# A change to a kernel

A Trainium2 kernel in Tile. Each change is traced through the code before it is run; then its result is given, and at the end why.

## The inputs

From the reference program:

~~~python
D_MODEL = 1024
BATCH = 1
SEQ = 1024
DEPTH = 1
DEC_BATCH = 8
DEC_SEQ = 4
PAST_LEN = 8192
PAGE_SIZE = 128
D_MIX = D_MODEL
D_POOL = D_MIX // 4
POOL_WINDOWS = (2, 4, 8, 16)
POOL_GROUPS = len(POOL_WINDOWS)
POOL_GC = D_POOL // POOL_GROUPS
POOL_PAST = max(POOL_WINDOWS) - 1
D_SCONV = (D_MIX - D_POOL) // 2
D_CCONV = D_MIX - D_POOL - D_SCONV
SCONV_K = 3
CCONV_K = 31
FFN_K = 3
D_FF = ((8 * D_MODEL // 3 + 127) // 128) * 128
D_IN = D_POOL + 3 * D_SCONV + 2 * D_CCONV
EPS = 1e-6
kernel_name = "hybrid_pool_shortconv_conformer_decoder_step"
_drawn_inputs = setup_inputs
def setup_inputs(seed: int = 0) -> dict:
    key = jax.random.key(seed)
    ks = iter(jax.random.split(key, 32))
    def nrm(shape, s):
        return jax.random.normal(next(ks), shape, jnp.float32) * s
    return {
        "x_prompt": nrm((BATCH, SEQ, D_MODEL), 1.0),
        "x_sample": nrm((DEC_BATCH, DEC_SEQ, D_MODEL), 1.0),
        "c_prompt": nrm((BATCH, D_MODEL), 1.0),
        "c_sample": nrm((DEC_BATCH, D_MODEL), 1.0),
        "state_pool": nrm((DEPTH, DEC_BATCH, POOL_PAST, D_POOL), 1.0),
        "state_sconv": nrm((DEPTH, DEC_BATCH, SCONV_K - 1, D_SCONV), 1.0),
        "state_cconv": nrm((DEPTH, DEC_BATCH, CCONV_K - 1, D_CCONV), 0.5),
        "state_ffn": nrm((DEPTH, DEC_BATCH, FFN_K - 1, 2 * D_FF), 1.0),
        "w_ada": nrm((DEPTH, D_MODEL, 6 * D_MODEL), 0.5 * D_MODEL ** -0.5),
        "b_ada": nrm((DEPTH, 6 * D_MODEL), 0.01),
        "g_mix_pre": 1.0 + nrm((DEPTH, D_MODEL), 0.05),
        "g_mix_post": 1.0 + nrm((DEPTH, D_MODEL), 0.05),
        "g_ffn_pre": 1.0 + nrm((DEPTH, D_MODEL), 0.05),
        "g_ffn_post": 1.0 + nrm((DEPTH, D_MODEL), 0.05),
        "w_in": nrm((DEPTH, D_MODEL, D_IN), D_MODEL ** -0.5),
        "pool_w": nrm((DEPTH, POOL_GROUPS, POOL_GC, POOL_GC), POOL_GC ** -0.5),
        "pool_scale": 1.0 + nrm((DEPTH, D_POOL), 0.1),
        "sconv_w": nrm((DEPTH, SCONV_K, D_SCONV), SCONV_K ** -0.5),
        "cconv_w": nrm((DEPTH, CCONV_K, D_CCONV), CCONV_K ** -0.5),
        "cconv_b": nrm((DEPTH, D_CCONV), 0.01),
        "cln_g": 1.0 + nrm((DEPTH, D_CCONV), 0.05),
        "cln_b": nrm((DEPTH, D_CCONV), 0.01),
        "w_out": nrm((DEPTH, D_MIX, D_MODEL), D_MIX ** -0.5),
        "w_up": nrm((DEPTH, D_MODEL, 2 * D_FF), D_MODEL ** -0.5),
        "ffn_conv_w": nrm((DEPTH, FFN_K, 2 * D_FF), FFN_K ** -0.5),
        "w_down": nrm((DEPTH, D_FF, D_MODEL), D_FF ** -0.5),
    }
def setup_inputs(seed=0):
    import zlib
    import numpy as np
    out = dict(_drawn_inputs(seed))
    spreads = {}
    factors = {'b_ada': 2.889,
     'g_mix_post': 3.58,
     'g_ffn_post': 3.922,
     'pool_scale': 3.739,
     'cconv_b': 8.0,
     'cln_g': 8.0,
     'cln_b': 60.472}
    for name, (base, spread) in spreads.items():
        noise = np.random.default_rng([zlib.crc32(name.encode()), seed]).standard_normal(out[name].shape)
        drawn = base * np.exp(spread * noise) if base else spread * noise
        out[name] = __import__('jax').numpy.asarray(drawn.astype(out[name].dtype))
    for name, factor in factors.items():
        out[name] = (out[name] * factor).astype(out[name].dtype)
    return out
~~~

## The kernel

This version passes the check below.

~~~python
from contextlib import ExitStack
import numpy as np
import concourse.bass as bass
import concourse.tile as tile
from concourse import mybir
from concourse.masks import make_identity
from concourse._compat import with_exitstack
F32 = mybir.dt.float32
F32R = mybir.dt.float32r
AF = mybir.ActivationFunctionType
ALU = mybir.AluOpType
PSUM = bass.MemoryType.PSUM
P = 128
D = 1024
KT = D // P
NPR = 1024
NS, ST = 8, 4
T = NPR + NS * ST
CW = T // 3
NT = 9
FF = 2816
FT = FF // P
EPS = 1e-6
M_POOL, M_HB, M_BG, M_CG, M_AC, M_BC = 0, 2, 5, 8, 11, 14
POOL_W = (2, 4, 8, 16)
PP, SP_, CP = 15, 2, 30
PAR_LAYOUT = [
    ("b1", 16), ("b2", 16), ("gpre1", 8), ("gpre2", 8), ("cw", 93), ("cb", 3),
    ("clg", 3), ("clb", 3), ("sw", 9), ("psc", 2), ("fw", 132), ("pfix", 32),
]
PAR_OFF = {}
_o = 0
for _n, _w in PAR_LAYOUT:
    PAR_OFF[_n] = (_o, _w)
    _o += _w
NPAR = _o
def tile_rows(i):
    return P if i < 8 else NS * ST
@with_exitstack
def body(ctx: ExitStack, tc: tile.TileContext, a, o):
    nc = tc.nc
    act, dve, pool, pe, sync = nc.scalar, nc.vector, nc.gpsimd, nc.tensor, nc.sync
    const = ctx.enter_context(tc.tile_pool(name="const", bufs=1))
    stream = ctx.enter_context(tc.tile_pool(name="stream", bufs=2))
    small = ctx.enter_context(tc.tile_pool(name="small", bufs=4))
    bd_cm = tc.tile_pool(name="bd", bufs=1, reuse_waits="tile")
    bd = bd_cm.__enter__()
    cT = const.tile([P, KT, 9], F32, name="cT")
    sync.dma_start(cT, a["cT"])
    par = const.tile([P, NPAR], F32, name="par")
    sync.dma_start(par, a["par"])
    def pr(name, i=None):
        off, w = PAR_OFF[name]
        return par[:, off:off + w] if i is None else par[:, off + i:off + i + 1]
    scT = const.tile([P, KT, 32], F32, name="scT")
    pool.memset(scT, 0.0)
    act.activation(scT[:, :, 0:9], cT, AF.Silu)
    ident = const.tile([P, P], F32, name="ident")
    make_identity(nc, ident)
    ones = const.tile([P, P], F32, name="ones")
    dve.memset(ones, 1.0 / 384.0)
    one1 = const.tile([P, P], F32, name="one1")
    dve.memset(one1, 1.0)
    nhalf = const.tile([P, 11], F32, name="nhalf")
    dve.memset(nhalf, -0.5)
    aT = [const.tile([P, KT, 9], F32, name=f"aT{i}") for i in range(2)]
    bT = [const.tile([P, KT, 9], F32, name=f"bT{i}") for i in range(2)]
    x1d = tc.dram_tile([T, D], F32, name="x1d")
    gd = tc.dram_tile([9, 2048], F32, name="gd")
    psB_cm = tc.tile_pool(name="psB", bufs=2, space=PSUM)
    psB = psB_cm.__enter__()
    psA_cm = tc.tile_pool(name="psA", bufs=2, space=PSUM, reuse_waits="tile")
    psA = psA_cm.__enter__()
    ctx.enter_context(tc.manual_schedule(engines={mybir.EngineType.PE}))
    def psa():
        return psA.tile([P, 3, 512], F32, name="psa")
    def psb():
        return psB.tile([P, 512], F32, name="psb")
    def split_stream(src, shape):
        raw = stream.tile([P, 1024], F32, name="raw")
        hi = stream.tile([P, 1024], F32R, name="whi")
        lo = stream.tile([P, 1024], F32R, name="wlo")
        if shape == 3:
            sync.dma_start(raw.rearrange("p (k m) -> p k m", m=P), src)
        else:
            sync.dma_start(raw, src)
        act.copy(hi, raw)
        dve.tensor_tensor(out=lo, in0=raw, in1=hi.bitcast(F32), op=ALU.subtract)
        if shape == 3:
            return hi.rearrange("p (k m) -> p k m", m=P), lo.rearrange("p (k m) -> p k m", m=P)
        return hi, lo
    def rstd_of(ss, rows, scale):
        ms = small.tile([P, 1], F32, name="ms")
        dve.tensor_scalar(out=ms[:rows], in0=ss[:rows], scalar1=scale, scalar2=EPS, op0=ALU.mult, op1=ALU.add)
        r = small.tile([P, 1], F32, name="rs")
        pool.tensor_tensor(out=r[:rows], in0=ms[:rows], in1=nhalf[:rows, 0:1], op=ALU.pow)
        return r
    def ada_chunk(wpool, blk, j):
        bname, gname = ("b1", "gpre1") if blk == 0 else ("b2", "gpre2")
        ch = wpool.tile([P, KT, 512], F32, name="adaw")
        sync.dma_start(ch, a["ada"][blk, j])
        ps = psb()
        for k in range(KT):
            for g in range(4):
                pe.matmul(ps[32 * g:32 * g + 32, 0:P], lhsT=scT[:, k, :], rhs=ch[:, k, g * P:(g + 1) * P],
                          start=(k == 0), stop=(k == KT - 1), tile_position=(0, 32 * g))
        ad = wpool.tile([P, P], F32, name="ad")
        act.copy(ad, ps[:, 0:P])
        pt = psb()
        pe.transpose(pt[:, 0:P], ad, ident)
        pv = pt[:, 0:P].rearrange("p (g r) -> p g r", r=32)
        off = PAR_OFF[bname][0]
        bias = par[:, off + 4 * j:off + 4 * j + 4].unsqueeze(2).broadcast_to([P, 4, 9])
        goff = PAR_OFF[gname][0]
        gb = par[:, goff + 2 * j:goff + 2 * j + 2].unsqueeze(2).broadcast_to([P, 2, 9])
        dve.tensor_tensor(out=bT[blk][:, 2 * j:2 * j + 2, :], in0=pv[:, 0:2, 0:9], in1=bias[:, 0:2], op=ALU.add)
        tmp = wpool.tile([P, 2, 9], F32, name="adt")
        dve.tensor_tensor(out=tmp, in0=pv[:, 2:4, 0:9], in1=bias[:, 2:4], op=ALU.add)
        dve.scalar_tensor_tensor(out=aT[blk][:, 2 * j:2 * j + 2, :], in0=tmp, scalar=1.0, in1=gb,
                                 op0=ALU.add, op1=ALU.mult)
    hh = bd.tile([P, KT, T], F32R, name="hh")
    hl = bd.tile([P, KT, T], F32R, name="hl")
    ya_cm = tc.tile_pool(name="ya", bufs=1, side="right")
    ya = ya_cm.__enter__()
    lnp_cm = tc.tile_pool(name="lnp", bufs=1, side="right")
    lnp = lnp_cm.__enter__()
    yb = ya.tile([P, KT, T], F32, name="yb")
    p0_cm = tc.tile_pool(name="p0", bufs=2)
    p0 = p0_cm.__enter__()
    for i in range(NT):
        rows = tile_rows(i)
        xt = p0.tile([P, D], F32, name="xt", bufs=3)
        sync.dma_start(xt[:rows], a["x"][i * P:i * P + rows, :])
        junk = p0.tile([P, D], F32, name="junk", bufs=1)
        ss = small.tile([P, 1], F32, name="ss")
        act.activation(junk[:rows], xt[:rows], AF.Square, accum_out=ss[:rows])
        r = rstd_of(ss, rows, 1.0 / D)
        xn = p0.tile([P, D], F32, name="xn")
        dve.tensor_scalar(out=xn[:rows], in0=xt[:rows], scalar1=r[:rows], scalar2=None, op0=ALU.mult)
        for q in range(2):
            pt = psb()
            pv = pt.rearrange("p (k n) -> p k n", n=P)[:, :, 0:rows]
            for kk in range(4):
                k = 4 * q + kk
                pe.transpose(pv[:, kk, :], xn[:rows, k * P:(k + 1) * P], ident[:rows, :rows])
            dst = yb[:, 4 * q:4 * q + 4, i * P:i * P + rows]
            if q == 0:
                act.copy(dst, pv)
            else:
                dve.tensor_copy(dst, pv)
    def make_h(j):
        for k in (2 * j, 2 * j + 1):
            dve.tensor_scalar(out=yb[:, k, 0:NPR], in0=yb[:, k, 0:NPR], scalar1=aT[0][:, k, 0:1],
                              scalar2=bT[0][:, k, 0:1], op0=ALU.mult, op1=ALU.add)
        sv = yb[:, 2 * j:2 * j + 2, NPR:T].rearrange("p k (s t) -> p k s t", t=ST)
        for op, m in ((ALU.mult, aT[0]), (ALU.add, bT[0])):
            mb = m[:, 2 * j:2 * j + 2, 1:9].unsqueeze(3).broadcast_to([P, 2, NS, ST])
            dve.tensor_tensor(out=sv, in0=sv, in1=mb, op=op)
        for k in (2 * j, 2 * j + 1):
            act.copy(hh[:, k, :], yb[:, k, :])
            dve.tensor_tensor(out=hl[:, k, :], in0=yb[:, k, :], in1=hh[:, k, :].bitcast(F32), op=ALU.subtract)
    def mm_k(ps, w, k, ah, al, cs=(0, 1, 2)):
        hi, lo = w
        for n, (wt, h) in enumerate(((hi, ah), (hi, al), (lo, ah))):
            for c in cs:
                pe.matmul(ps[:, c, 0:CW], lhsT=wt[:, k, :], rhs=h[:, k, c * CW:(c + 1) * CW],
                          start=(k == 0 and n == 0), stop=(k == KT - 1 and n == 2))
    ada_chunk(p0, 0, 0)
    make_h(0)
    w_b, w_a = split_stream(a["w_in"][M_BC], 3), split_stream(a["w_in"][M_AC], 3)
    ps_b, ps_a = psa(), psa()
    for j in range(1, 4):
        ada_chunk(p0, 0, j)
        make_h(j)
        for k in (2 * j - 2, 2 * j - 1):
            mm_k(ps_b, w_b, k, hh, hl)
            mm_k(ps_a, w_a, k, hh, hl)
    for ps, w in ((ps_b, w_b), (ps_a, w_a)):
        for k in (6, 7):
            mm_k(ps, w, k, hh, hl)
    p0_cm.__exit__(None, None, None)
    def flat(ps):
        return ps[:, :, 0:CW]
    def v3(t):
        return t.rearrange("p (c n) -> p c n", n=CW)
    def ps_parts(ps):
        return (ps[:, 0:2, 0:CW], ps[:, 2, 0:320], ps[:, 2, 320:CW].rearrange("p (s t) -> p s t", t=ST))
    def flat_parts(t):
        return (t[:, 0:704].rearrange("p (c n) -> p c n", n=CW), t[:, 704:NPR],
                t[:, NPR:T].rearrange("p (s t) -> p s t", t=ST))
    def ext_parts(e, past):
        w = past + ST
        return (e[:, past:past + 704].rearrange("p (c n) -> p c n", n=CW), e[:, past + 704:past + NPR],
                e[:, past + NPR:past + NPR + NS * w].rearrange("p (s w) -> p s w", w=w)[:, :, past:w])
    def ext_state(e, past):
        w = past + ST
        return e[:, past + NPR:past + NPR + NS * w].rearrange("p (s w) -> p s w", w=w)[:, :, 0:past]
    def ext_new(e, past):
        w = past + ST
        return e[:, NPR:NPR + 9 * w].rearrange("p (s w) -> p s w", w=w)[:, :, 0:past]
    def acc_parts(t):
        v = t[:, 1026:1026 + 48].rearrange("p (s w) -> p s w", w=6) if t.shape[1] >= 1074 else None
        return (t[:, 0:704].rearrange("p (c n) -> p c n", n=CW), t[:, 704:NPR], v[:, :, 0:ST])
    sq_rows = lnp.tile([P, CW], F32, name="row")
    rs_rows = lnp.tile([P, CW], F32, name="row2")
    def ln_mean():
        for c in range(3):
            yv = yb[:, 5:8, c * CW:(c + 1) * CW]
            pm = psb()
            for j in range(3):
                pe.matmul(pm[:, 0:CW], lhsT=ones, rhs=yv[:, j, :], start=(j == 0), stop=(j == 2))
            dve.tensor_tensor(out=yv, in0=yv, in1=pm[:, 0:CW].unsqueeze(1).broadcast_to([P, 3, CW]), op=ALU.subtract)
    def ln_var():
        pv = psb()
        for c in range(3):
            rw = slice(32 * c, 32 * c + 1)
            for j in range(3):
                sq = lnp.tile([P, CW], F32, name="sq", bufs=2)
                act.activation(sq, yb[:, 5 + j, c * CW:(c + 1) * CW], AF.Square)
                pe.matmul(pv[rw, 0:CW], lhsT=ones[:, 0:1], rhs=sq, start=(j == 0), stop=(j == 2), tile_position=(0, 32 * c))
        for c in range(3):
            rw = slice(32 * c, 32 * c + 1)
            act.copy(sq_rows[rw, :], pv[rw, 0:CW])
            vt = small.tile([32, 11], F32, name="vt")
            sync.dma_start(vt, sq_rows[rw, :])
            dve.tensor_scalar(out=vt, in0=vt, scalar1=EPS, scalar2=None, op0=ALU.add)
            rt = small.tile([32, 11], F32, name="rt")
            pool.tensor_tensor(out=rt, in0=vt, in1=nhalf[0:32, :], op=ALU.pow)
            sync.dma_start(rs_rows[rw, :], rt)
    def ln_apply():
        for c in range(3):
            yv = yb[:, 5:8, c * CW:(c + 1) * CW]
            rw = slice(32 * c, 32 * c + 1)
            pr_ = psb()
            pe.matmul(pr_[:, 0:CW], lhsT=one1[rw, :], rhs=rs_rows[rw, :], start=True, stop=True, tile_position=(32 * c, 0))
            dve.tensor_tensor(out=yv, in0=yv, in1=pr_[:, 0:CW].unsqueeze(1).broadcast_to([P, 3, CW]), op=ALU.mult)
            for j in range(3):
                act.activation(yv[:, j, :], yv[:, j, :], AF.Silu, scale=pr("clg", j), bias=pr("clb", j))
    man_cm = tc.manual_schedule(engines={mybir.EngineType.DVE, mybir.EngineType.Activation})
    man_cm.__enter__()
    with tc.tile_pool(name="p1", bufs=1, reuse_waits="tile") as p1:
        cext = []
        for t in range(3):
            e = p1.tile([P, NPR + 9 * (CP + ST)], F32, name=f"cext{t}")
            pool.memset(e[:, 0:CP], 0.0)
            sync.dma_start(ext_state(e, CP), a["st_cc"][t])
            cext.append(e)
        sst = p1.tile([P, 3, NS, SP_], F32, name="sst")
        sync.dma_start(sst, a["st_sc"])
        pw = p1.tile([P, 2, P], F32, name="pw")
        sync.dma_start(pw, a["pw"])
        nsc = p1.tile([P, 3, 9, SP_], F32, name="nsc")
        cscr = p1.tile([P, 992], F32, name="cscr")
        def w1056():
            return p1.tile([P, T], F32, name="w1056", bufs=3)
        def glu(t, ps_b, ps_a):
            sg = w1056()
            act.activation(v3(sg), flat(ps_b), AF.Sigmoid)
            yield
            for d, s, g in zip(ext_parts(cext[t], CP), ps_parts(ps_a), flat_parts(sg)):
                dve.tensor_tensor(out=d, in0=s, in1=g, op=ALU.mult)
            y, off = yb[:, 5 + t, :], PAR_OFF["cw"][0] + 31 * t
            act.activation(y[:, 0:NPR], cext[t][:, 0:NPR], AF.Identity, scale=par[:, off:off + 1], bias=pr("cb", t))
            sync.dma_start(o["n_cc"][t], ext_new(cext[t], CP))
            yield
        def conv31(t):
            e, y = cext[t], yb[:, 5 + t, :]
            off = PAR_OFF["cw"][0] + 31 * t
            ev = e[:, CP + NPR:CP + NPR + NS * 34].rearrange("p (s w) -> p s w", w=34)
            scr = cscr[:, 0:992].rearrange("p (s t k) -> p s t k", t=ST, k=31)
            wb = par[:, off:off + 31].unsqueeze(1).broadcast_to([P, NS, 31])
            for u in range(ST):
                dve.tensor_tensor(out=scr[:, :, u, :], in0=ev[:, :, u:u + 31], in1=wb, op=ALU.mult)
            yield
            ys = y[:, NPR:T]
            dve.tensor_reduce(out=ys.rearrange("p (s t) -> p s t", t=ST), in_=scr, op=ALU.add, axis=mybir.AxisListType.X)
            dve.tensor_scalar(out=ys, in0=ys, scalar1=pr("cb", t), scalar2=None, op0=ALU.add)
            yield
            for k in range(1, 31):
                dve.scalar_tensor_tensor(out=y[:, 0:NPR], in0=e[:, k:k + NPR], scalar=par[:, off + k:off + k + 1],
                                         in1=y[:, 0:NPR], op0=ALU.mult, op1=ALU.add)
                yield
        convs = []
        def fill(n):
            while n > 0 and convs:
                if next(convs[0], 0) == 0:
                    convs.pop(0)
                else:
                    n -= 1
        def pool_tile(p, ps):
            L = PP + NPR + NS * (PP + ST)
            u = p1.tile([P, L + ST], F32, name="pu")
            pool.memset(u[:, 0:PP], 0.0)
            sync.dma_start(ext_state(u, PP), a["st_p"][p])
            for d, s in zip(ext_parts(u, PP), ps_parts(ps)):
                act.copy(d, s)
            sync.dma_start(o["n_p"][p], ext_new(u, PP))
            A = p1.tile([P, L], F32, name="pA")
            B = p1.tile([P, L], F32, name="pB")
            fill(1)
            def dbl(dst, src, s, f, rows):
                dve.tensor_tensor(out=dst[rows, f:L], in0=src[rows, f:L], in1=src[rows, f - s:L - s], op=ALU.add)
            lo_, hi_ = slice(0, 64), slice(64, 128)
            allr = slice(0, 128)
            if p == 0:
                dbl(B, u, 1, 1, lo_)
                dbl(A, u, 1, 1, hi_)
                dbl(B, A, 2, 3, hi_)
                halves = ((lo_, B, 2), (hi_, B, 4))
            else:
                dbl(A, u, 1, 1, allr)
                dbl(B, A, 2, 3, allr)
                dbl(A, B, 4, 7, allr)
                dbl(B, A, 8, 15, hi_)
                halves = ((lo_, A, 8), (hi_, B, 16))
            pl = w1056()
            fo = PAR_OFF["pfix"][0] + 16 * p
            for rows, S, w in halves:
                dve.tensor_tensor(out=S[rows, PP:PP + 16], in0=S[rows, PP:PP + 16], in1=par[rows, fo:fo + 16], op=ALU.mult)
                dve.scalar_tensor_tensor(out=pl[rows, 0:NPR], in0=S[rows, PP:PP + NPR], scalar=1.0 / w,
                                         in1=u[rows, PP:PP + NPR], op0=ALU.mult, op1=ALU.subtract)
                dve.scalar_tensor_tensor(out=flat_parts(pl)[2][rows], in0=ext_parts(S, PP)[2][rows], scalar=1.0 / w,
                                         in1=ext_parts(u, PP)[2][rows], op0=ALU.mult, op1=ALU.subtract)
            def project():
                for c in range(3):
                    pp = psb()
                    pe.matmul(pp[:, 0:CW], lhsT=pw[:, p, :], rhs=pl[:, c * CW:(c + 1) * CW], start=True, stop=True)
                    act.activation(yb[:, p, c * CW:(c + 1) * CW], pp[:, 0:CW], AF.Copy, scale=pr("psc", p))
            return project
        def gates():
            g = psb()
            for c in range(4):
                ch = p1.tile([P, 2, 2048], F32, name="adaw")
                sync.dma_start(ch, a["adag"][c])
                for kk in range(2):
                    k = 2 * c + kk
                    for j in range(4):
                        pe.matmul(g[32 * j:32 * j + 32, :], lhsT=scT[:, k, :], rhs=ch[:, kk, 512 * j:512 * (j + 1)],
                                  start=(k == 0), stop=(k == KT - 1), tile_position=(0, 32 * j))
            gb = w1056()
            gg = w1056()
            sync.dma_start(gb[:, 0:512], a["gateb"])
            sync.dma_start(gg[:, 0:512], a["gateg"])
            def out():
                dve.tensor_tensor(out=gb[:, 0:512], in0=g, in1=gb[:, 0:512], op=ALU.add)
                dve.tensor_tensor(out=gb[:, 0:512], in0=gb[:, 0:512], in1=gg[:, 0:512], op=ALU.mult)
                for j in range(4):
                    sync.dma_start(gd[:, 512 * j:512 * (j + 1)], gb[32 * j:32 * j + 9, 0:512])
            return out
        seq = [M_BC + 1, M_AC + 1, M_BC + 2, M_AC + 2, M_POOL, M_POOL + 1]
        for t in range(3):
            seq += [M_HB + t, M_CG + t, M_BG + t]
        ws, pss = {}, {"a": ps_a, "b": ps_b}
        def prep(n):
            if n < len(seq):
                ws[n] = split_stream(a["w_in"][seq[n]], 3)
        def mm(n):
            pss[n] = psa()
            for k in range(KT):
                mm_k(pss[n], ws[n], k, hh, hl)
        sc = {}
        def hb(t, ps):
            b = w1056()
            act.copy(v3(b), flat(ps))
            z = p1.tile([P, 1078], F32, name="zext")
            pool.memset(z[:, 0:2], 0.0)
            act.copy(ext_state(z, SP_), sst[:, t])
            sc[t] = (b, z)
        def cg(t, ps):
            b, z = sc[t]
            for d, s, g in zip(ext_parts(z, SP_), ps_parts(ps), flat_parts(b)):
                dve.tensor_tensor(out=d, in0=s, in1=g, op=ALU.mult)
            acc = p1.tile([P, 1074], F32, name="sacc")
            wo = PAR_OFF["sw"][0] + 3 * t
            act.activation(acc[:, 0:1072], z[:, 2:1074], AF.Copy, scale=par[:, wo + 2:wo + 3])
            fill(2)
            for k in (1, 0):
                dve.scalar_tensor_tensor(out=acc[:, 0:1072], in0=z[:, k:k + 1072], scalar=par[:, wo + k:wo + k + 1],
                                         in1=acc[:, 0:1072], op0=ALU.mult, op1=ALU.add)
            dve.tensor_copy(nsc[:, t], ext_new(z, SP_))
            sc[t] = acc
        def bg(t, ps):
            for d, s, g in zip(flat_parts(yb[:, 2 + t, :]), ps_parts(ps), acc_parts(sc[t])):
                dve.tensor_tensor(out=d, in0=s, in1=g, op=ALU.mult)
        prep(0)
        g0 = glu(0, ps_b, ps_a)
        next(g0)
        prep(1)
        mm(0)
        next(g0)
        convs.append(conv31(0))
        fill(4)
        mm(1)
        ada_chunk(p1, 1, 0)
        g1 = glu(1, pss[0], pss[1])
        next(g1)
        prep(2)
        fill(9)
        mm(2)
        next(g1)
        convs.append(conv31(1))
        prep(3)
        fill(7)
        mm(3)
        ada_chunk(p1, 1, 1)
        g2 = glu(2, pss[2], pss[3])
        next(g2)
        prep(4)
        fill(9)
        mm(4)
        next(g2)
        convs.append(conv31(2))
        prep(5)
        fill(6)
        mm(5)
        ada_chunk(p1, 1, 2)
        pj0 = pool_tile(0, pss[4])
        prep(6)
        fill(4)
        mm(6)
        ada_chunk(p1, 1, 3)
        pj1 = pool_tile(1, pss[5])
        prep(7)
        fill(1)
        pj0()
        mm(7)
        hb(0, pss[6])
        prep(8)
        pj1()
        g_out = gates()
        fill(13)
        mm(8)
        cg(0, pss[7])
        prep(9)
        fill(3)
        mm(9)
        bg(0, pss[8])
        g_out()
        prep(10)
        fill(5)
        mm(10)
        hb(1, pss[9])
        prep(11)
        fill(8)
        mm(11)
        cg(1, pss[10])
        prep(12)
        fill(3)
        mm(12)
        bg(1, pss[11])
        prep(13)
        fill(6)
        mm(13)
        hb(2, pss[12])
        prep(14)
        fill(8)
        mm(14)
        cg(2, pss[13])
        fill(999)
        bg(2, pss[14])
        sync.dma_start(o["n_sc"], nsc)
    man_cm.__exit__(None, None, None)
    psA_cm.__exit__(None, None, None)
    def load_gate(wpool, which):
        G = wpool.tile([P, D], F32, name="G", bufs=1)
        Gs = wpool.tile([NS * ST, D], F32, name="Gs", bufs=1)
        sync.dma_start(G, gd[0:1, which * D:(which + 1) * D].broadcast_to([P, D]))
        sync.dma_start(Gs, gd[1:9, which * D:(which + 1) * D].unsqueeze(1).broadcast_to([NS, ST, D]))
        return G, Gs
    def y_split(wpool, src, k, g):
        hi = wpool.tile([P, 384], F32R, name="yhi", bufs=4)
        lo = wpool.tile([P, 384], F32R, name="ylo", bufs=4)
        n = 384 if g < 2 else 256
        s = src[:, k, 384 * g:384 * g + n]
        act.copy(hi[:, 0:n], s)
        dve.tensor_tensor(out=lo[:, 0:n], in0=s, in1=hi[:, 0:n].bitcast(F32), op=ALU.subtract)
        if g == 2:
            ss_ = src[:, k, NPR:T].unsqueeze(1).broadcast_to([P, 2, 32])
            v = hi[:, 256:384].rearrange("p (r q n) -> p r q n", q=2, n=32)
            act.copy(v[:, :, 0, :], ss_)
            dve.tensor_tensor(out=v[:, :, 1, :], in0=ss_, in1=v[:, :, 0, :].bitcast(F32), op=ALU.subtract)
        return hi, lo
    def proj_k(ps, i, g, ys, wk, first, last):
        hi, lo = ys
        whi, wlo = wk
        cs = slice(P * (i - 3 * g), P * (i - 3 * g) + P)
        if i == 8:
            passes = ((hi, whi), (hi, wlo))
        else:
            passes = ((hi, whi), (lo, whi), (hi, wlo))
        for n, (s, w) in enumerate(passes):
            for c in range(2):
                pe.matmul(ps[:, c, :], lhsT=s[:, cs], rhs=w[:, 512 * c:512 * (c + 1)],
                          start=(first and n == 0), stop=(last and n == len(passes) - 1))
    def post(wpool, i, ps, G, Gs, xsrc):
        rows = tile_rows(i)
        pf = ps.rearrange("p c n -> p (c n)")
        xt = wpool.tile([P, D], F32, name="px")
        sync.dma_start(xt[:rows], xsrc[i * P:i * P + rows, :])
        t = wpool.tile([P, D], F32, name="pt")
        if i == 8:
            act.copy(t[0:32], pf[32:64])
            dve.tensor_tensor(out=t[0:32], in0=pf[0:32], in1=t[0:32], op=ALU.add)
            src, g = t[0:32], Gs
        else:
            src, g = pf, G
        ss = small.tile([P, 1], F32, name="ss")
        act.activation(pf[:rows] if i == 8 else t, src, AF.Square, accum_out=ss[:rows])
        r = rstd_of(ss, rows, 1.0 / D)
        dve.scalar_tensor_tensor(out=t[:rows], in0=src, scalar=r[:rows], in1=g[:rows], op0=ALU.mult, op1=ALU.mult)
        dve.tensor_tensor(out=t[:rows], in0=t[:rows], in1=xt[:rows], op=ALU.add)
        return xt, t
    psC_cm = tc.tile_pool(name="psC", bufs=3, space=PSUM, reuse_waits="tile")
    psC = psC_cm.__enter__()
    hh2 = bd.tile([P, KT, T], F32R, name="hh")
    hl2 = bd.tile([P, KT, T], F32R, name="hl")
    with tc.tile_pool(name="p2", bufs=2, reuse_waits="tile") as p2:
        G, Gs = load_gate(p2, 0)
        RES = (5, 6, 7)
        res = {}
        def w_get(k):
            if k in RES:
                if k not in res:
                    hi = p2.tile([P, D], F32R, name=f"rh{k}", bufs=1)
                    lo = p2.tile([P, D], F32R, name=f"rl{k}", bufs=1)
                    raw = stream.tile([P, 1024], F32, name="raw")
                    sync.dma_start(raw, a["w_out"][k])
                    act.copy(hi, raw)
                    dve.tensor_tensor(out=lo, in0=raw, in1=hi.bitcast(F32), op=ALU.subtract)
                    res[k] = (hi, lo)
                return res[k]
            return split_stream(a["w_out"][k], 2)
        def finish(i, ps):
            rows = tile_rows(i)
            xt, t = post(p2, i, ps, G, Gs, a["x"])
            sync.dma_start(x1d[i * P:i * P + rows, :], t[:rows])
            ss = small.tile([P, 1], F32, name="ss")
            act.activation(xt[:rows], t[:rows], AF.Square, accum_out=ss[:rows])
            r = rstd_of(ss, rows, 1.0 / D)
            dve.tensor_scalar(out=xt[:rows], in0=t[:rows], scalar1=r[:rows], scalar2=None, op0=ALU.mult)
            def back():
                h2 = p2.tile([P, KT, P], F32, name="h2f", bufs=1)
                for q in range(2):
                    pt = psb()
                    pv = pt.rearrange("p (k n) -> p k n", n=P)[:, :, 0:rows]
                    for kk in range(4):
                        k = 4 * q + kk
                        pe.transpose(pv[:, kk, :], xt[:rows, k * P:(k + 1) * P], ident[:rows, :rows])
                    if i < 8:
                        for kk in range(4):
                            k = 4 * q + kk
                            sa, sb = aT[1][:, k, 0:1], bT[1][:, k, 0:1]
                            if kk % 2 == 0:
                                dve.tensor_scalar(out=h2[:, k, :], in0=pv[:, kk, :], scalar1=sa, scalar2=sb,
                                                  op0=ALU.mult, op1=ALU.add)
                            else:
                                act.activation(h2[:, k, :], pv[:, kk, :], AF.Identity, scale=sa, bias=sb)
                    else:
                        hv = h2[:, 4 * q:4 * q + 4, 0:32].rearrange("p k (s t) -> p k s t", t=ST)
                        sv = pv.rearrange("p k (s t) -> p k s t", t=ST)
                        ma = aT[1][:, 4 * q:4 * q + 4, 1:9].unsqueeze(3).broadcast_to([P, 4, NS, ST])
                        mb = bT[1][:, 4 * q:4 * q + 4, 1:9].unsqueeze(3).broadcast_to([P, 4, NS, ST])
                        dve.tensor_tensor(out=hv, in0=sv, in1=ma, op=ALU.mult)
                        dve.tensor_tensor(out=hv, in0=hv, in1=mb, op=ALU.add)
                dh = hh2[:, :, i * P:i * P + rows]
                act.copy(dh, h2[:, :, 0:rows])
                dve.tensor_tensor(out=hl2[:, :, i * P:i * P + rows], in0=h2[:, :, 0:rows], in1=dh.bitcast(F32),
                                  op=ALU.subtract)
            return back
        def mm_up(ps, w, k, cs, sub=None):
            hi, lo = w
            for n, (wt, h) in enumerate(((hi, hh2), (hi, hl2), (lo, hh2))):
                for c in cs:
                    pe.matmul(ps[:, c if sub is None else sub, 0:CW], lhsT=wt[:, k, :], rhs=h[:, k, c * CW:(c + 1) * CW],
                              start=(k == 0 and n == 0), stop=(k == KT - 1 and n == 2))
        backs = []
        for g in range(3):
            tiles = (3 * g, 3 * g + 1, 3 * g + 2) if g < 2 else (8, 6, 7)
            if g == 0:
                blocks = ((0,), (1,), (2,), (3,), (4,), (5,), (6, 7))
            else:
                blocks = ((5, 0), (1,), (2,), (3,), (4,), (6, 7))
            pss, nxt = {}, []
            for bi, blk in enumerate(blocks):
                yw = [(k, y_split(p2, yb, k, g), w_get(k)) for k in blk]
                for i in tiles:
                    if bi == 0:
                        pss[i] = psC.tile([P, 2, 512], F32, name="psc")
                    for k, ys, wk in yw:
                        proj_k(pss[i], i, g, ys, wk, k == blocks[0][0], k == blocks[-1][-1])
                    if bi == 0 and backs:
                        backs.pop(0)()
                    if bi == len(blocks) - 1:
                        nxt.append(finish(i, pss[i]))
                if g == 0 and bi == 0:
                    ln_mean()
                if g == 0 and bi == 1:
                    ln_var()
                if g == 0 and bi == 4:
                    ln_apply()
            backs = nxt
        ws = [split_stream(a["w_up"][m], 3) for m in (0, FT)]
        up0 = []
        for w in ws:
            ps = psC.tile([P, 2, 512], F32, name="psc")
            for k in range(KT):
                mm_up(ps, w, k, (0, 1))
                if k in (3, 7) and backs:
                    backs.pop(0)()
            up0.append(ps)
        up0c = []
        for w in ws:
            ps = psb()
            for k in range(KT):
                mm_up(ps.unsqueeze(1), w, k, (2,), 0)
            up0c.append(ps)
    lnp_cm.__exit__(None, None, None)
    ya_cm.__exit__(None, None, None)
    fe_cm = tc.tile_pool(name="fe", bufs=1, side="right", reuse_waits="tile")
    fe = fe_cm.__enter__()
    ff = fe.tile([P, FT, T], F32, name="ff")
    with tc.tile_pool(name="p3", bufs=1, reuse_waits="tile") as p3:
        fst = p3.tile([P, 2 * FT, 9, 2], F32, name="fst")
        sync.dma_start(fst, a["st_f"])
        exts = []
        for i in range(2):
            e = p3.tile([P, 1078], F32, name=f"fext{i}")
            pool.memset(e[:, 0:2], 0.0)
            exts.append(e)
        def up_half(m, ps, parts=None):
            e = exts[0 if m < FT else 1]
            dve.tensor_copy(ext_state(e, 2), fst[:, m, 1:9, :])
            for d, s in zip(ext_parts(e, 2), parts or ps_parts(ps)):
                act.copy(d, s)
            acc = p3.tile([P, 1074], F32, name="facc", bufs=2)
            wo = PAR_OFF["fw"][0] + 3 * m
            act.activation(acc[:, 0:1072], e[:, 2:1074], AF.Copy, scale=par[:, wo + 2:wo + 3])
            for k in (1, 0):
                dve.scalar_tensor_tensor(out=acc[:, 0:1072], in0=e[:, k:k + 1072], scalar=par[:, wo + k:wo + k + 1],
                                         in1=acc[:, 0:1072], op0=ALU.mult, op1=ALU.add)
            dve.tensor_copy(fst[:, m], ext_new(e, 2))
            return acc
        def up_mm(m):
            w = split_stream(a["w_up"][m], 3)
            ps = psA.tile([P, 3, 512], F32, name="psa")
            for k in range(KT):
                mm_k(ps, w, k, hh2, hl2)
            return ps
        def parts0(n):
            c = up0c[n]
            return (up0[n][:, :, 0:CW], c[:, 0:320], c[:, 320:CW].rearrange("p (s t) -> p s t", t=ST))
        def gated(i, ga, va):
            dve.tensor_tensor(out=ff[:, i, 0:NPR], in0=ga[:, 0:NPR], in1=va[:, 0:NPR], op=ALU.mult)
            dve.tensor_tensor(out=flat_parts(ff[:, i, :])[2], in0=acc_parts(ga)[2], in1=acc_parts(va)[2], op=ALU.mult)
        ga = up_half(0, None, parts0(0))
        act.activation(ga[:, 0:1072], ga[:, 0:1072], AF.Silu)
        gated(0, ga, up_half(FT, None, parts0(1)))
        psC_cm.__exit__(None, None, None)
        psA_cm = tc.tile_pool(name="psA2", bufs=2, space=PSUM, reuse_waits="tile")
        psA = psA_cm.__enter__()
        for i in range(1, FT):
            ga = up_half(i, up_mm(i))
            act.activation(ga[:, 0:1072], ga[:, 0:1072], AF.Silu)
            gated(i, ga, up_half(i + FT, up_mm(i + FT)))
        sync.dma_start(o["n_f"], fst)
    psA_cm.__exit__(None, None, None)
    bd_cm.__exit__(None, None, None)
    psB_cm.__exit__(None, None, None)
    psD = ctx.enter_context(tc.tile_pool(name="psD", bufs=4, space=PSUM, reuse_waits="tile"))
    p4 = ctx.enter_context(tc.tile_pool(name="p4", bufs=2, reuse_waits="tile"))
    G, Gs = load_gate(p4, 1)
    for g in range(3):
        tiles = (3 * g, 3 * g + 1, 3 * g + 2) if g < 2 else (8, 6, 7)
        pss = {}
        blocks = [(0, 1)] + [(k,) for k in range(2, FT - 2)] + [(FT - 2, FT - 1)]
        for blk in blocks:
            yw = [(k, y_split(p4, ff, k, g), split_stream(a["w_down"][k], 2)) for k in blk]
            for i in tiles:
                if i not in pss:
                    pss[i] = psD.tile([P, 2, 512], F32, name="psd")
                for k, ys, wk in yw:
                    proj_k(pss[i], i, g, ys, wk, k == 0, k == FT - 1)
                if blk[-1] == FT - 1:
                    rows = tile_rows(i)
                    xt, t = post(p4, i, pss[i], G, Gs, x1d)
                    sync.dma_start(o["y"][i * P:i * P + rows, :], t[:rows])
    fe_cm.__exit__(None, None, None)
INS = {
    "x": (T, D), "cT": (P, KT, 9), "par": (P, NPAR), "ada": (2, 4, P, KT, 512), "adag": (4, P, 2, 2048),
    "gateb": (P, 512), "gateg": (P, 512), "w_in": (17, P, KT, P), "w_out": (KT, P, D), "w_up": (2 * FT, P, KT, P),
    "w_down": (FT, P, D), "pw": (P, 2, P), "st_cc": (3, P, NS, CP), "st_sc": (P, 3, NS, SP_), "st_p": (2, P, NS, PP),
    "st_f": (P, 2 * FT, 9, 2),
}
OUTS = {
    "y": (T, D), "n_p": (2, P, 9, PP), "n_sc": (P, 3, 9, SP_), "n_cc": (3, P, 9, CP), "n_f": (P, 2 * FT, 9, 2),
}
def feat(v):
    v = np.asarray(v)
    return np.moveaxis(v.reshape(v.shape[:-1] + (-1, P)), -1, 0)
def lay_out(i):
    i = {k: np.asarray(v) for k, v in i.items()}
    f32 = np.float32
    m = {}
    m["x"] = np.concatenate([i["x_prompt"][0], i["x_sample"].reshape(-1, D)], 0)
    c = np.concatenate([i["c_prompt"], i["c_sample"]], 0)
    m["cT"] = feat(c).transpose(0, 2, 1)
    wa, ba = i["w_ada"][0], i["b_ada"][0]
    sh1, sc1, gt1, sh2, sc2, gt2 = np.split(wa, 6, axis=1)
    bs = np.split(ba, 6)
    def chunks(sh, sc):
        s = sh.reshape(KT, P, 4, 256)
        q = sc.reshape(KT, P, 4, 256)
        return np.concatenate([s, q], -1).transpose(2, 1, 0, 3)
    m["ada"] = np.stack([chunks(sh1, sc1), chunks(sh2, sc2)])
    m["adag"] = np.concatenate([gt1, gt2], 1).reshape(4, 2, P, 2048).transpose(0, 2, 1, 3)
    rep = lambda v: np.repeat(v.reshape(4, 1, 512), 32, axis=1).reshape(P, 512)
    m["gateb"] = rep(np.concatenate([bs[2], bs[5]]))
    m["gateg"] = rep(np.concatenate([i["g_mix_post"][0], i["g_ffn_post"][0]]))
    par = {}
    for n, (s, q) in (("b1", (bs[0], bs[1])), ("b2", (bs[3], bs[4]))):
        par[n] = np.stack([feat(s).reshape(P, 4, 2), feat(q).reshape(P, 4, 2)], 2).reshape(P, 16)
    par["gpre1"], par["gpre2"] = feat(i["g_mix_pre"][0]), feat(i["g_ffn_pre"][0])
    par["cw"] = feat(i["cconv_w"][0]).transpose(0, 2, 1).reshape(P, 93)
    par["cb"], par["clg"], par["clb"] = (feat(i[n][0]) for n in ("cconv_b", "cln_g", "cln_b"))
    par["sw"] = feat(i["sconv_w"][0]).transpose(0, 2, 1).reshape(P, 9)
    par["psc"] = feat(i["pool_scale"][0])
    par["fw"] = feat(i["ffn_conv_w"][0]).transpose(0, 2, 1).reshape(P, 132)
    fix = np.zeros((4, 64, 16), f32)
    for g, w in enumerate(POOL_W):
        fix[g] = (w / np.minimum(np.arange(16) + 1, w)).astype(f32)
    par["pfix"] = fix.reshape(2, P, 16).transpose(1, 0, 2).reshape(P, 32)
    m["par"] = np.concatenate([par[n] for n, _ in PAR_LAYOUT], 1)
    tl = lambda w: w.reshape(KT, P, -1, P).transpose(2, 1, 0, 3)
    m["w_in"], m["w_up"] = tl(i["w_in"][0]), tl(i["w_up"][0])
    m["w_out"] = i["w_out"][0].reshape(KT, P, D)
    m["w_down"] = i["w_down"][0].reshape(FT, P, D)
    pw = np.zeros((P, 2, P), f32)
    for g in range(4):
        r = 64 * (g % 2)
        pw[r:r + 64, g // 2, r:r + 64] = i["pool_w"][0, g]
    m["pw"] = pw
    st = lambda n: np.moveaxis(feat(i[n][0]), 3, 1)
    m["st_cc"] = st("state_cconv").transpose(1, 0, 2, 3)
    m["st_p"] = st("state_pool").transpose(1, 0, 2, 3)
    m["st_sc"] = st("state_sconv")
    sf = np.zeros((P, 2 * FT, 9, 2), f32)
    sf[:, :, 1:] = st("state_ffn")
    m["st_f"] = sf
    return {n: np.ascontiguousarray(m[n]) for n in INS}
def kernel(**inputs):
    import concourse.bacc as bacc
    from concourse.bass_utils import run_bass_kernel_spmd
    arrays = lay_out(inputs)
    nc = bacc.Bacc("TRN2", target_bir_lowering=False, num_devices=1)
    a = {n: nc.dram_tensor(f"in_{n}", s, F32, kind="ExternalInput").ap() for n, s in INS.items()}
    o = {n: nc.dram_tensor(f"out_{n}", s, F32, kind="ExternalOutput").ap() for n, s in OUTS.items()}
    with tile.TileContext(nc) as tc:
        body(tc, a, o)
    res = run_bass_kernel_spmd(nc, [{f"in_{n}": v for n, v in arrays.items()}], core_ids=[0]).results[0]
    y = res["out_y"]
    def state(v, tile_first, n):
        v = v if tile_first else v.transpose(1, 0, 2, 3)
        v = np.ascontiguousarray(v.transpose(2, 3, 0, 1)).reshape(9, n, -1)
        return v[None, 0:1], v[None, 1:9]
    pp, sp = state(res["out_n_p"], True, PP)
    psc, ssc = state(res["out_n_sc"], False, SP_)
    pcc, scc = state(res["out_n_cc"], True, CP)
    pf, sf = state(res["out_n_f"], False, 2)
    return (y[None, 0:NPR], y[NPR:].reshape(NS, ST, D), pp, psc, pcc, pf, sp, ssc, scc, sf)
~~~

## The check

Each version is built for the chip and then run in the instruction-level simulator with its race detector on. The run must end, and the outputs must be finite and agree with the reference within bounds. A version can fail by a data race, a semaphore race, a deadlock, NaN or inf, wrong values, a read of memory that it has not written, or a refusal by the build. The simulator fills memory that was never written with NaN and refuses most reads of bytes that still belong to an earlier tile. Tile gives a tile its slot at its first write; tiles of one tag take their slots in the order in which the code first writes them, while other ready work may be reordered; a deadlock over slots is found when the kernel is built.

## Change 1, to the kernel above

~~~diff
--- before.py
+++ after.py
@@ -95,8 +95,8 @@
         r = small.tile([P, 1], F32, name="rs")
         pool.tensor_tensor(out=r[:rows], in0=ms[:rows], in1=nhalf[:rows, 0:1], op=ALU.pow)
         return r
-    def ada_chunk(wpool, blk, j):
-        bname, gname = ("b1", "gpre1") if blk == 0 else ("b2", "gpre2")
+    ada_st = {}
+    def ada_mm(wpool, blk, j):
         ch = wpool.tile([P, KT, 512], F32, name="adaw")
         sync.dma_start(ch, a["ada"][blk, j])
         ps = psb()
@@ -104,17 +104,22 @@
             for g in range(4):
                 pe.matmul(ps[32 * g:32 * g + 32, 0:P], lhsT=scT[:, k, :], rhs=ch[:, k, g * P:(g + 1) * P],
                           start=(k == 0), stop=(k == KT - 1), tile_position=(0, 32 * g))
-        ad = wpool.tile([P, P], F32, name="ad")
-        act.copy(ad, ps[:, 0:P])
+        ada_st[blk, j] = ps
+    def ada_evac(blk, j):
+        ad = small.tile([P, P], F32, name="ad", bufs=2)
+        act.copy(ad, ada_st[blk, j][:, 0:P])
+        ada_st[blk, j] = ad
+    def ada_fin(blk, j):
+        bname, gname = ("b1", "gpre1") if blk == 0 else ("b2", "gpre2")
         pt = psb()
-        pe.transpose(pt[:, 0:P], ad, ident)
+        pe.transpose(pt[:, 0:P], ada_st[blk, j], ident)
         pv = pt[:, 0:P].rearrange("p (g r) -> p g r", r=32)
         off = PAR_OFF[bname][0]
         bias = par[:, off + 4 * j:off + 4 * j + 4].unsqueeze(2).broadcast_to([P, 4, 9])
         goff = PAR_OFF[gname][0]
         gb = par[:, goff + 2 * j:goff + 2 * j + 2].unsqueeze(2).broadcast_to([P, 2, 9])
         dve.tensor_tensor(out=bT[blk][:, 2 * j:2 * j + 2, :], in0=pv[:, 0:2, 0:9], in1=bias[:, 0:2], op=ALU.add)
-        tmp = wpool.tile([P, 2, 9], F32, name="adt")
+        tmp = small.tile([P, 2, 9], F32, name="adt", bufs=2)
         dve.tensor_tensor(out=tmp, in0=pv[:, 2:4, 0:9], in1=bias[:, 2:4], op=ALU.add)
         dve.scalar_tensor_tensor(out=aT[blk][:, 2 * j:2 * j + 2, :], in0=tmp, scalar=1.0, in1=gb,
                                  op0=ALU.add, op1=ALU.mult)
@@ -165,12 +170,16 @@
             for c in cs:
                 pe.matmul(ps[:, c, 0:CW], lhsT=wt[:, k, :], rhs=h[:, k, c * CW:(c + 1) * CW],
                           start=(k == 0 and n == 0), stop=(k == KT - 1 and n == 2))
-    ada_chunk(p0, 0, 0)
+    ada_mm(p0, 0, 0)
+    ada_evac(0, 0)
+    ada_fin(0, 0)
     make_h(0)
     w_b, w_a = split_stream(a["w_in"][M_BC], 3), split_stream(a["w_in"][M_AC], 3)
     ps_b, ps_a = psa(), psa()
     for j in range(1, 4):
-        ada_chunk(p0, 0, j)
+        ada_mm(p0, 0, j)
+        ada_evac(0, j)
+        ada_fin(0, j)
         make_h(j)
         for k in (2 * j - 2, 2 * j - 1):
             mm_k(ps_b, w_b, k, hh, hl)
@@ -253,16 +262,18 @@
         cscr = p1.tile([P, 992], F32, name="cscr")
         def w1056():
             return p1.tile([P, T], F32, name="w1056", bufs=3)
-        def glu(t, ps_b, ps_a):
+        sgs = {}
+        def glu(t, ps_b):
             sg = w1056()
             act.activation(v3(sg), flat(ps_b), AF.Sigmoid)
-            yield
-            for d, s, g in zip(ext_parts(cext[t], CP), ps_parts(ps_a), flat_parts(sg)):
+            sgs[t] = sg
+        def glu_mul(t, ps_a):
+            for d, s, g in zip(ext_parts(cext[t], CP), ps_parts(ps_a), flat_parts(sgs[t])):
                 dve.tensor_tensor(out=d, in0=s, in1=g, op=ALU.mult)
             y, off = yb[:, 5 + t, :], PAR_OFF["cw"][0] + 31 * t
             act.activation(y[:, 0:NPR], cext[t][:, 0:NPR], AF.Identity, scale=par[:, off:off + 1], bias=pr("cb", t))
             sync.dma_start(o["n_cc"][t], ext_new(cext[t], CP))
-            yield
+            convs.append(conv31(t))
         def conv31(t):
             e, y = cext[t], yb[:, 5 + t, :]
             off = PAR_OFF["cw"][0] + 31 * t
@@ -287,7 +298,9 @@
                     convs.pop(0)
                 else:
                     n -= 1
-        def pool_tile(p, ps):
+        pus = {}
+        def pool_ev(p):
+            ps = pss[4 + p]
             L = PP + NPR + NS * (PP + ST)
             u = p1.tile([P, L + ST], F32, name="pu")
             pool.memset(u[:, 0:PP], 0.0)
@@ -295,9 +308,12 @@
             for d, s in zip(ext_parts(u, PP), ps_parts(ps)):
                 act.copy(d, s)
             sync.dma_start(o["n_p"][p], ext_new(u, PP))
+            pus[p] = u
+        def pool_tile(p, ps):
+            L = PP + NPR + NS * (PP + ST)
+            u = pus[p]
             A = p1.tile([P, L], F32, name="pA")
             B = p1.tile([P, L], F32, name="pB")
-            fill(1)
             def dbl(dst, src, s, f, rows):
                 dve.tensor_tensor(out=dst[rows, f:L], in0=src[rows, f:L], in1=src[rows, f - s:L - s], op=ALU.add)
             lo_, hi_ = slice(0, 64), slice(64, 128)
@@ -327,26 +343,6 @@
                     pe.matmul(pp[:, 0:CW], lhsT=pw[:, p, :], rhs=pl[:, c * CW:(c + 1) * CW], start=True, stop=True)
                     act.activation(yb[:, p, c * CW:(c + 1) * CW], pp[:, 0:CW], AF.Copy, scale=pr("psc", p))
             return project
-        def gates():
-            g = psb()
-            for c in range(4):
-                ch = p1.tile([P, 2, 2048], F32, name="adaw")
-                sync.dma_start(ch, a["adag"][c])
-                for kk in range(2):
-                    k = 2 * c + kk
-                    for j in range(4):
-                        pe.matmul(g[32 * j:32 * j + 32, :], lhsT=scT[:, k, :], rhs=ch[:, kk, 512 * j:512 * (j + 1)],
-                                  start=(k == 0), stop=(k == KT - 1), tile_position=(0, 32 * j))
-            gb = w1056()
-            gg = w1056()
-            sync.dma_start(gb[:, 0:512], a["gateb"])
-            sync.dma_start(gg[:, 0:512], a["gateg"])
-            def out():
-                dve.tensor_tensor(out=gb[:, 0:512], in0=g, in1=gb[:, 0:512], op=ALU.add)
-                dve.tensor_tensor(out=gb[:, 0:512], in0=gb[:, 0:512], in1=gg[:, 0:512], op=ALU.mult)
-                for j in range(4):
-                    sync.dma_start(gd[:, 512 * j:512 * (j + 1)], gb[32 * j:32 * j + 9, 0:512])
-            return out
         seq = [M_BC + 1, M_AC + 1, M_BC + 2, M_AC + 2, M_POOL, M_POOL + 1]
         for t in range(3):
             seq += [M_HB + t, M_CG + t, M_BG + t]
@@ -382,81 +378,64 @@
         def bg(t, ps):
             for d, s, g in zip(flat_parts(yb[:, 2 + t, :]), ps_parts(ps), acc_parts(sc[t])):
                 dve.tensor_tensor(out=d, in0=s, in1=g, op=ALU.mult)
+        ada = {}
+        def gates_mm(c):
+            if c == 0:
+                ada["g"] = psb()
+            g = ada["g"]
+            ch = p1.tile([P, 2, 2048], F32, name="adaw")
+            sync.dma_start(ch, a["adag"][c])
+            for kk in range(2):
+                k = 2 * c + kk
+                for j in range(4):
+                    pe.matmul(g[32 * j:32 * j + 32, :], lhsT=scT[:, k, :], rhs=ch[:, kk, 512 * j:512 * (j + 1)],
+                              start=(k == 0), stop=(k == KT - 1), tile_position=(0, 32 * j))
+        def gates_out():
+            g = ada["g"]
+            gb = w1056()
+            gg = w1056()
+            sync.dma_start(gb[:, 0:512], a["gateb"])
+            sync.dma_start(gg[:, 0:512], a["gateg"])
+            dve.tensor_tensor(out=gb[:, 0:512], in0=g, in1=gb[:, 0:512], op=ALU.add)
+            dve.tensor_tensor(out=gb[:, 0:512], in0=gb[:, 0:512], in1=gg[:, 0:512], op=ALU.mult)
+            for j in range(4):
+                sync.dma_start(gd[:, 512 * j:512 * (j + 1)], gb[32 * j:32 * j + 9, 0:512])
+        def step(n, front=(), pe_mid=(), after=(), n1=0, n2=0):
+            mm(n)
+            for f in pe_mid:
+                f()
+            for f in front:
+                f()
+            fill(n1)
+            prep(n + 1)
+            for f in after:
+                f()
+            fill(n2)
+        pj = {}
+        def pool_do(p):
+            pj[p] = pool_tile(p, pss[4 + p])
+        A = lambda j: ada_mm(p1, 1, j)
+        E = lambda j: ada_evac(1, j)
+        F = lambda j: ada_fin(1, j)
         prep(0)
-        g0 = glu(0, ps_b, ps_a)
-        next(g0)
-        prep(1)
-        mm(0)
-        next(g0)
-        convs.append(conv31(0))
-        fill(4)
-        mm(1)
-        ada_chunk(p1, 1, 0)
-        g1 = glu(1, pss[0], pss[1])
-        next(g1)
-        prep(2)
-        fill(9)
-        mm(2)
-        next(g1)
-        convs.append(conv31(1))
-        prep(3)
-        fill(7)
-        mm(3)
-        ada_chunk(p1, 1, 1)
-        g2 = glu(2, pss[2], pss[3])
-        next(g2)
-        prep(4)
-        fill(9)
-        mm(4)
-        next(g2)
-        convs.append(conv31(2))
-        prep(5)
-        fill(6)
-        mm(5)
-        ada_chunk(p1, 1, 2)
-        pj0 = pool_tile(0, pss[4])
-        prep(6)
-        fill(4)
-        mm(6)
-        ada_chunk(p1, 1, 3)
-        pj1 = pool_tile(1, pss[5])
-        prep(7)
-        fill(1)
-        pj0()
-        mm(7)
-        hb(0, pss[6])
-        prep(8)
-        pj1()
-        g_out = gates()
-        fill(13)
-        mm(8)
-        cg(0, pss[7])
-        prep(9)
-        fill(3)
-        mm(9)
-        bg(0, pss[8])
-        g_out()
-        prep(10)
-        fill(5)
-        mm(10)
-        hb(1, pss[9])
-        prep(11)
-        fill(8)
-        mm(11)
-        cg(1, pss[10])
-        prep(12)
-        fill(3)
-        mm(12)
-        bg(1, pss[11])
-        prep(13)
-        fill(6)
-        mm(13)
-        hb(2, pss[12])
-        prep(14)
-        fill(8)
-        mm(14)
-        cg(2, pss[13])
-        fill(999)
+        glu(0, ps_b)
+        step(0, front=[lambda: glu_mul(0, ps_a)], n1=2, n2=3)
+        step(1, front=[lambda: glu(1, pss[0])], pe_mid=[lambda: A(0)], n1=3, n2=6)
+        step(2, front=[lambda: glu_mul(1, pss[1]), lambda: E(0)],
+             pe_mid=[lambda: A(1)], n1=2, n2=5)
+        step(3, front=[lambda: glu(2, pss[2]), lambda: E(1)], pe_mid=[lambda: F(0), lambda: A(2)], n1=3, n2=6)
+        step(4, front=[lambda: glu_mul(2, pss[3]), lambda: E(2)],
+             pe_mid=[lambda: F(1), lambda: A(3)], n1=2, n2=5)
+        step(5, front=[lambda: pool_ev(0), lambda: E(3)], pe_mid=[lambda: F(2)], n1=2, after=[lambda: pool_do(0)], n2=2)
+        step(6, front=[lambda: pool_ev(1)], pe_mid=[lambda: F(3), lambda: gates_mm(0)], n1=1, after=[lambda: pool_do(1)])
+        step(7, front=[lambda: hb(0, pss[6])], pe_mid=[lambda: pj[0](), lambda: gates_mm(1)], n1=2, n2=6)
+        step(8, front=[lambda: cg(0, pss[7])], pe_mid=[lambda: pj[1](), lambda: gates_mm(2)], n2=3)
+        step(9, front=[lambda: bg(0, pss[8])], pe_mid=[lambda: gates_mm(3)], n1=1, n2=6)
+        step(10, front=[lambda: hb(1, pss[9])], n1=2, after=[gates_out], n2=5)
+        step(11, front=[lambda: cg(1, pss[10])], n2=3)
+        step(12, front=[lambda: bg(1, pss[11])], n1=1, n2=5)
+        step(13, front=[lambda: hb(2, pss[12])], n1=2, n2=6)
+        step(14, front=[lambda: cg(2, pss[13])], n2=999)
         bg(2, pss[14])
         sync.dma_start(o["n_sc"], nsc)
     man_cm.__exit__(None, None, None)
~~~

### Trace

1. Hunks in order.
 - `ada_chunk` becomes `ada_mm`, `ada_evac`, `ada_fin`. `ad` and `adt` move from p0/p1 into `small`, each with `bufs=2`. `psb` tiles now stay live between the parts.
 - The p0 calls use the three parts.
 - `glu` is split into `glu`/`glu_mul`; tags `w1056`, `cext`, `psa`.
 - `pool_tile` is split into `pool_ev`/`pool_tile`; tags `pu`, `pA`, `pB`.
 - `gates` becomes `gates_mm(c)`, `gates_out`; one `psb` tile is held from step 6 to step 10.
 - The hand-written sequence becomes `step(n, ...)` for n = 0..14; order `mm`, `pe_mid`, `front`, `fill`, `prep`, `after`, `fill`.

2. Does `psa` (two slots) always have a release before the next tile?
 - At entry `ps_b` and `ps_a` hold both. `glu(0, ps_b)` precedes `step(0)`, so `mm(0)` takes the slot of `ps_b`. `glu_mul(0, ps_a)` in step 0 frees the other for `mm(1)`.
 - Middle: `mm(6)` needs `pss[4]`, released by `pool_ev(0)` in step 5; `mm(7)` needs `pss[5]`, released by `pool_ev(1)` in step 6.
 - Last: `mm(14)` needs `pss[12]`, released by `bg(1, pss[12 - 1])` for 11 and by `hb(2, pss[12])` in step 13 for 12. From step 1 on each `front` reads pss[n-1], the glu/pool ones too, checked here: step 4 reads `pss[3]`, step 5 reads `pss[4]`. Every release stands earlier in the code than its taker.

3. Does `psb` (two slots) lock up?
 - Step 1: A(0) takes one. Step 2: A(1) takes the other, then E(0) frees the first. Step 3: F(0) takes E(0)'s slot, then A(2) needs another while ada1 and the F(0) transpose are live.
 - E(1), which frees ada1, stands after A(2) in the code. Could A(2) wait for it in a circle? The F(0) tile is freed by its DVE adds, which precede in DVE order and need only the transpose. E(1) also does not need A(2): ACT has only `glu(2, pss[2])` before it, from `mm(2)`. Either free slot comes without A(2).
 - Step 4 repeats with F(1), A(3), and E(2). E(2) follows the ACT seed of `glu_mul(2)`, which needs DVE products behind F(1)'s adds; none needs A(3).
 - Step 6: F(3) and `g`. From there `g` holds one slot. `pj[0]()` in step 7 cycles three `pp` through the other, each freed by its own ACT copy; ACT has nothing from later in front of that copy. Step 8 likewise. No cycle.

4. Accumulation of `g` across steps 6 to 9: `start=(k == 0)`, `stop=(k == KT - 1)`, with k = 2c + kk, c = 0..3. Other matmuls between go to other banks. The Trainium skill (PSUM) states that `first_mm` clears only its bank and written quadrants, so `g` keeps its bits; the four j write four separate quadrants.

5. `w1056`, three slots: sg0, sg1, sg2, pl0 (step 5), pl1 (6), b0 (7), b1, gb, gg (10), b2 (13). sg2 is read in step 4, pl0 in step 7, pl1 in step 8, b0 in `cg(0)` in step 8. Between them, b1, gb and gg take the slots of pl0, pl1 and b0; b2 in step 13 follows `gates_out` and its gd stores. All readers precede.

6. Single slots. `pu`: `pool_do(0)` in step 5 reads u0 before `pool_ev(1)` writes u1 in step 6; ACT waits for DVE work already in code. `pA`/`pB` likewise. `zext`: `cg(0)` in step 8, `hb(1)` in step 10. `sacc`: `bg(0)` in step 9, `cg(1)` in step 11. `adaw`: each load waits for the preceding matmuls. Stream: `prep(n+1)` needs ws[n-1], spent by `mm(n-1)`.

7. Values. Does each name exist when read? `sgs[1]` is set in step 1, read in step 2; `pus[p]` is set in `front`, read in `after`; `pj[0]` set in step 5, called in step 7; `pj[1]` set in 6, called in 8. `ada_st[1, j]` goes PSUM to `ad` in E(j), then F(j): steps 1/2/3, 2/3/4, 3/4/5, 4/5/6. The lambdas use constant indices. `conv31(t)` is queued after its seed, and `n2=999` in step 14 drains all 32 yields per tile. `gd` is written in step 10, before `load_gate`. `ad` with two buffers: E(2) needs F(0), in step 3. Values agree.

8. Space. `small` lives to the end, unlike p0/p1, so the move raises every later phase. Bytes per partition, each tile rounded up to 32:
 - const: cT 288, par 325·4 = 1300 → 1312, scT 1024, ident/ones/one1 1536, nhalf 64, aT/bT 1152: 5376.
 - stream: 6·4096 = 24576.
 - small before: ms, rs, ss 12·32 = 384; vt, rt 8·64 = 512: 896. New: ad 2·512 + adt 2·96 = 1216.
 - bd: 2·33792 = 67584.
 Common total: 98432 before, 99648 after.

9. p1 phase: ya 33792, lnp 5632. p1 after the change: cext 16032, sst 192, pw 1024, nsc 224, cscr 3968, w1056 12672, pu 4800, pA/pB 9536, adaw 16384, zext 4320, sacc 4320 = 73472. Total 99648 + 39424 + 73472 = 212544. The Trainium skill (SBUF) gives 224 KiB less 16 KiB, about 208 KiB = 212992. 448 bytes remain.

10. p2 phase: G, Gs 8192, yhi/ylo 12288, rh/rl 24576, px/pt 16384, h2f 4096 = 65536; with 99648 + 39424 it is 204608. Fits.

11. p3 phase: ya and lnp are gone, bd is still open, and `ff` is 22·1056·4 = 92928. p3: fst 44·9·2·4 = 3168, fext 2·4320, facc 2·4320: 20448. Before: 98432 + 92928 + 20448 = 211808, fits. After: 99648 + 92928 + 20448 = 213024, which is 32 bytes above 212992. No p3 tile shrinks in exchange, since p3 never held `ad` or `adt`. The left stack (120096) and the right-side `ff` would overlap.

12. How firm is that? Without rounding the p3 total is 212384 and fits; with the 32-byte rounding that Tile applies to SBUF tiles it does not. The exact usable figure is stated only as approximate, so the margin is thin.

13. p4 phase: bd closed, so 67584 bytes return; small growth there is harmless.

14. Weighing: the slot orders, accumulations and values close (riskiest: A(2)'s `psb` slot in step 3, closed by F(0)'s adds). The one open fault is the permanent 1216 bytes in `small`, which push the `ff` phase past the limit; it would be met at build, on every schedule. The forecast is a build refusal for lack of SBUF, with a pass as the alternative if the true limit or rounding is slightly kinder.

Verdict before the run: the build refuses it (chance of passing: 42 in 100).

### Result

The version was refused by the build.

~~~text
ValueError: Not enough space for pool "p3" with 19.96875 kb per partition, max_allocated=0 in MemoryType.SB. There was 19.78125 kb per partition left
  Pool allocated at kernel.py:601
  line 737, in kernel: body(tc, a, o)
~~~

## Trying a fix

Steps 8 and 11 found this: `ad` and `adt` add 1216 bytes to `small` for good. `p3` asks 19.96875 kb (20448 bytes) and 19.78125 kb (20256) is left, 192 short. Both tiles belong in `p0` and `p1`, which close earlier.

~~~diff
--- before.py
+++ after.py
@@ -106,9 +106,9 @@
                           start=(k == 0), stop=(k == KT - 1), tile_position=(0, 32 * g))
         ada_st[blk, j] = ps
-    def ada_evac(blk, j):
-        ad = small.tile([P, P], F32, name="ad", bufs=2)
+    def ada_evac(wpool, blk, j):
+        ad = wpool.tile([P, P], F32, name="ad", bufs=2)
         act.copy(ad, ada_st[blk, j][:, 0:P])
         ada_st[blk, j] = ad
-    def ada_fin(blk, j):
+    def ada_fin(wpool, blk, j):
         bname, gname = ("b1", "gpre1") if blk == 0 else ("b2", "gpre2")
         pt = psb()
@@ -120,5 +120,5 @@
         gb = par[:, goff + 2 * j:goff + 2 * j + 2].unsqueeze(2).broadcast_to([P, 2, 9])
         dve.tensor_tensor(out=bT[blk][:, 2 * j:2 * j + 2, :], in0=pv[:, 0:2, 0:9], in1=bias[:, 0:2], op=ALU.add)
-        tmp = small.tile([P, 2, 9], F32, name="adt", bufs=2)
+        tmp = wpool.tile([P, 2, 9], F32, name="adt", bufs=2)
         dve.tensor_tensor(out=tmp, in0=pv[:, 2:4, 0:9], in1=bias[:, 2:4], op=ALU.add)
         dve.scalar_tensor_tensor(out=aT[blk][:, 2 * j:2 * j + 2, :], in0=tmp, scalar=1.0, in1=gb,
@@ -172,6 +172,6 @@
                           start=(k == 0 and n == 0), stop=(k == KT - 1 and n == 2))
     ada_mm(p0, 0, 0)
-    ada_evac(0, 0)
-    ada_fin(0, 0)
+    ada_evac(p0, 0, 0)
+    ada_fin(p0, 0, 0)
     make_h(0)
     w_b, w_a = split_stream(a["w_in"][M_BC], 3), split_stream(a["w_in"][M_AC], 3)
@@ -179,6 +179,6 @@
     for j in range(1, 4):
         ada_mm(p0, 0, j)
-        ada_evac(0, j)
-        ada_fin(0, j)
+        ada_evac(p0, 0, j)
+        ada_fin(p0, 0, j)
         make_h(j)
         for k in (2 * j - 2, 2 * j - 1):
@@ -416,6 +416,6 @@
             pj[p] = pool_tile(p, pss[4 + p])
         A = lambda j: ada_mm(p1, 1, j)
-        E = lambda j: ada_evac(1, j)
-        F = lambda j: ada_fin(1, j)
+        E = lambda j: ada_evac(p1, 1, j)
+        F = lambda j: ada_fin(p1, 1, j)
         prep(0)
         glu(0, ps_b)
~~~

`small` returns to 896 bytes, so `p3` finds 1216 bytes more against 192 missing. The `p1` phase keeps its total, since `p1` gains what `small` loses, and that pool was already placed. No `ad` or `adt` tile crosses from `p0` to `p1`, and both keep two buffers. The remaining risk is a slot cycle or a race that the refusal hid; the `psb`, `w1056` and `pu` orders close on a recount, so a pass is likely. Chance of passing: 88 in 100.

The patched version passed the check.

The run confirms that with `ad` and `adt` back in `p0` and `p1` the build places every pool and the check passes; it was not run on a chip. The patch cures the fault for the check. The split and both buffers stay, and no room is given up in the `p1` phase, whose total is the same with the tiles in `small` or in `p1`. Moving `adt` alone would free 2·96 = 192 bytes, exactly what is missing, with none spare; no run tested that.

## Why change 1 failed

The deciding rule, from code and message: a pool keeps its space until it closes, and `p3` must fit beside every pool still open. Before the change `ad` and `adt` came from `wpool`, that is `p0` or `p1`, so their bytes were returned before `fe` and `p3` were opened, and `p3` fitted with 1024 bytes to spare.

On a chip. The build refuses this version, so no program exists and nothing reaches a chip.

The trace in hindsight. Steps 8 and 11 decided it. Step 11 is false in its margin, "32 bytes above 212992": the message gives a shortage of 192. The listed terms recount to the same 213024, so 160 bytes are missing either from the list or from the assumed limit; the message does not say which. The doubt of step 12 about rounding is settled, since the message's figure for `p3` is the sum with 32-byte rounding, while the exact limit stays unknown. That the patched version, in which the sum of `p1` is the same, was built confirms that `p1` fitted, as step 9 found. Its margin is in doubt: if the 160 bytes lie in the limit or in a pool that is open in `p1` too, "448 bytes remain" should be 288. The patched version keeps the slot orders of steps 2 to 7, and its pass is in line with them. The trace named no second fault, and none showed.

To carry over. When a change moves a tile from a phase's pool into one that stays open longer, add its padded bytes times `bufs` to every other phase in which that pool is open, most of all the fullest, here `ff` with `p3`.
